# A change to a kernel

A Trainium2 kernel in raw Bass. Each change is traced through the code before it is run; then its result is given, and at the end why.

## The inputs

From the reference program:

~~~python
D_MODEL = 1024
BATCH = 1
SEQ = 256
DEPTH = 1
HEAD_DIM = 64
DILATED_GROUPS = ((128, 1), (512, 4), (2048, 16))
N_DIL = len(DILATED_GROUPS)
HEADS_PER_GROUP = 8
N_ATTN_HEADS = N_DIL * HEADS_PER_GROUP
ATTN_WIDTH = N_ATTN_HEADS * HEAD_DIM
ATTN_OUT_WIDTH = HEADS_PER_GROUP * HEAD_DIM
ATTN_BLOCK = 128
N_REL_BUCKETS = 32
REL_MAX_DISTANCE = 2048
D_INNER = 2 * D_MODEL
SSM_HEAD_DIM = 64
N_SSM_HEADS = D_INNER // SSM_HEAD_DIM
N_SSM_GROUPS = 4
HEADS_PER_SSM_GROUP = N_SSM_HEADS // N_SSM_GROUPS
D_STATE = 128
CONV_WIDTH = 4
SSD_CHUNK = 128
XBC_WIDTH = D_INNER + 2 * N_SSM_GROUPS * D_STATE
N_BRANCHES = 2
D_FF = -(-8 * D_MODEL // (3 * 256)) * 256
IN_PROJ_WIDTH = 3 * ATTN_WIDTH + D_INNER + XBC_WIDTH + N_SSM_HEADS + N_BRANCHES * D_MODEL
EPS = 1e-6
DEPTH_2 = 2
GRID_W = 64
CTX_LEN = 256
Q_BLOCK = 128
D_FF_2 = 2816
N_MOD = 9
ROPE_BASE = 10000.0
NEG = -1e30
A_HEADS = 8
A_KV_HEADS = 2
A_WINDOW = 128
B_HEADS = 4
B_V_DIM = 2 * HEAD_DIM
C_HEADS = 8
C_V = 64
def setup_inputs(seed=0):
    out = dict(first_inputs(seed))
    for name, value in second_inputs(seed + 1).items():
        if name != "x":
            out[name + "_2"] = value
    return out
def setup_inputs(seed=0):
    import zlib
    import numpy as np
    out = dict(_drawn_inputs(seed))
    spreads = {}
    factors = {'norm1_w': 3.155,
     'conv_b': 3.896,
     'ssm_norm_w': 5.359,
     'norm2_w': 4.305,
     'final_norm_w': 2.841,
     'a_q_norm_2': 8.0,
     'a_k_norm_2': 8.0,
     'a_sink_2': 8.0,
     'b_q_norm_2': 8.0,
     'b_k_norm_2': 8.0,
     'b_lambda_q1_2': 64.0,
     'b_lambda_k1_2': 64.0,
     'b_lambda_q2_2': 8.0,
     'b_lambda_k2_2': 8.0,
     'b_sub_norm_2': 6.444,
     'c_q_a_norm_2': 8.0,
     'c_kv_a_norm_2': 8.0,
     'c_w_uq_2': 3.077,
     'c_q_nope_norm_2': 8.0,
     'c_q_rope_norm_2': 8.0,
     'c_k_nope_norm_2': 8.0,
     'c_k_rope_norm_2': 8.0,
     'd_q_norm_2': 27.624,
     'd_k_norm_2': 30.631,
     'd_rpb_2': 41.036}
    for name, (base, spread) in spreads.items():
        noise = np.random.default_rng([zlib.crc32(name.encode()), seed]).standard_normal(out[name].shape)
        drawn = base * np.exp(spread * noise) if base else spread * noise
        out[name] = jnp.asarray(drawn.astype(out[name].dtype))
    for name, factor in factors.items():
        out[name] = (out[name] * factor).astype(out[name].dtype)
    return out
~~~

## The kernel

This version passes the check below. Parts that the changes do not touch are left out, as marked.

~~~python
from contextlib import ExitStack
import numpy as np
import concourse.bass as bass
from concourse import mybir
ALU = mybir.AluOpType
ACT = mybir.ActivationFunctionType
F32 = mybir.dt.float32
F32R = mybir.dt.float32r
AX = mybir.AxisListType
P = 128
S = 256
NT = S // P
D = 1024
KD = D // P
HD = 64
# ... lines 16 to 19 left out
NG = len(DILATIONS)
# ... lines 21 to 41 left out
SIDE = 4
WT = 512
TW = 256
MOD_BANK = 3
MOD_W = 2 * P
# ... lines 47 to 49 left out
ARENA = 26112
# ... lines 51 to 101 left out
    where, at = {}, 0
# ... lines 103 to 130 left out
def build(nc, W, consts, where, out):
    with ExitStack() as ctx:
        def sb(name, *free):
            return ctx.enter_context(nc.sbuf_tensor(name, [P, *free], F32))
        def sem(name):
            return ctx.enter_context(nc.semaphore(name))
# ... lines 137 to 144 left out
        arena = ctx.enter_context(nc.sbuf_tensor("arena", [P, ARENA], F32))
        def at(start, *free):
            n = int(np.prod(free))
            assert start + n <= ARENA
            names = " ".join("abc"[:len(free)])
            return arena[:, start:start + n] if len(free) == 1 else arena[:, start:start + n].rearrange(
                f"p ({names}) -> p {names}", **dict(zip("abc", free)))
# ... lines 152 to 157 left out
        resid = sb("resid", KD, 2 * S)
# ... lines 159 to 162 left out
        small = sb("small", 704)
        rstd = sb("rstd", 2 * S)
        squares = sb("squares", 2, 2 * S)
        cond = sb("cond", KD, 32)
        psum = ctx.enter_context(nc.psum_tensor("psum", [P, 8, 512], F32))
# ... lines 168 to 178 left out
        ident = C("ident")
# ... lines 180 to 199 left out
        te, ve, se, ge = nc.tensor, nc.vector, nc.scalar, nc.gpsimd
# ... lines 201 to 298 left out
        class LinearT(Stream):
# ... lines 300 to 322 left out
            def evac_scalar(self, act, step, i):
                b, part = divmod(i, self.per)
                if part == self.per - 1:
                    act.wait_ge(used, self.first + i + 1)
                    for n, t in enumerate(self.tiles):
                        g = b * len(self.tiles) + n
                        se.activation(self.dest[:, t, b * self.width:(b + 1) * self.width],
                                      psum[:, self.bank(g), 0:self.width], self.func).then_inc(evac_act, 1)
# ... lines 331 to 367 left out
        class Norm(Stage):
# ... lines 369 to 392 left out
            def scalar(self, act, step, i):
                if self.squares_at is not None:
                    for k in range(KD):
                        for event in self.have(k):
                            act.wait_ge(*event)
                        se.activation(self.squares_at[:, k, :], resid[:, k, self.a], ACT.Square).then_inc(norm_av, 1)
# ... lines 399 to 415 left out
            def vector(self, dve, step, i):
# ... lines 417 to 421 left out
                dest = resid if self.in_place else normed_raw
# ... lines 423 to 475 left out
        TOK, CTX, ALL = slice(0, S), slice(S, 2 * S), slice(0, 2 * S)
# ... lines 477 to 502 left out
        dta = small[:, 384:384 + NT * SH]
        a_exp = small[:, 448:448 + SH]
        dt_tmp = small[:, 512:512 + NT * SH]
        dt_raw = small[:, 576:576 + NT * SH].rearrange("p (t h) -> p t h", t=NT)
        la_t = squares[0:SH, 1, 0:S]
        group_rstd = rstd
        class Setup(Stage):
            def sync(self, sp, i):
                sp.dma_start(resid[:, :, TOK], W["x"]).then_inc(tokens_in, 16)
# ... lines 512 to 517 left out
                sp.dma_start(small[0:N_BUCKETS, 0:NG * HG], W["rel_bias"]).then_inc(rel_in, 16)
# ... lines 519 to 542 left out
        class Modulation(Stage):
# ... lines 544 to 547 left out
            def at(self, i):
                r, k = divmod(i, KD // 4 + 1)
                return self.first + r, 4 * k - 4
# ... lines 551 to 567 left out
            def tensor(self, pe, i):
# ... lines 569 to 572 left out
                elif k < 0:
                    pe.wait_ge(mod_rows, r)
                    for b in range(MOD_W // P):
                        last = te.transpose(psum[:, MOD_BANK, MOD_W + b * P:MOD_W + (b + 1) * P],
                                            mod_rows_sb[:, (r - 1) % 2, b * P:(b + 1) * P], ident)
# ... lines 578 to 598 left out
            def vector(self, dve, step, i):
                r, k = self.at(i)
                nb = MOD_W // P
                if k < 0 and i > 0:
# ... lines 603 to 605 left out
                    src = psum[:, MOD_BANK, MOD_W:2 * MOD_W].rearrange("p (b g s) -> p b g s", b=nb, g=4)[:, :, :, 0:2]
                    bias = col("b_mod", m, 4 * nb).rearrange("p (g b o) -> p b g o", b=nb, o=1)
                    ve.tensor_tensor(new, src, bias.to_broadcast([P, nb, 4, 2]), ALU.add).then_inc(mod_read, 1)
# ... lines 609 to 618 left out
        class RelRows(Stage):
# ... lines 620 to 625 left out
            def tensor(self, pe, i):
                pe.wait_ge(rel_in, 32)
                te.matmul(psum[0:NG * HG, SIDE, 0:TOEP], small[0:N_BUCKETS, 0:NG * HG],
# ... lines 629 to 671 left out
        class DtChain(Stage):
# ... lines 673 to 692 left out
            def vector(self, dve, step, i):
                if i == 0:
                    dve.wait_ge(*bank_free[self.stage.group + 1])
                    step(ve.tensor_tensor(dt_raw, dt_raw, row("dt_bias").rearrange("p (o h) -> p o h", o=1)
                                          .to_broadcast([P, NT, SH]), ALU.add))
# ... lines 698 to 703 left out
                    for t in range(NT):
# ... lines 705 to 712 left out
        class StateProducts(Stage):
            n = SG
            def tensor(self, pe, i):
# ... lines 716 to 718 left out
                for t in range(NT):
# ... lines 720 to 728 left out
        class TurnX(Stage):
            n = NT * KI // 4
            def tensor(self, pe, i):
# ... lines 732 to 737 left out
                for j in range(4):
                    last = te.transpose(psum[:, SIDE + i % 4, j * P:(j + 1) * P],
                                        conv[:, 4 * q + j, t * P:(t + 1) * P], ident)
# ... lines 741 to 752 left out
        class Scan(Stage):
            n = SH // 2 + 2
            def tensor(self, pe, i):
                if i < SH // 2:
# ... lines 757 to 761 left out
                    for j in range(2):
                        h = 2 * i + j
                        last = te.matmul(psum[:, SIDE + i % 2, j * S:(j + 1) * S],
                                         ident[0:SH, h:h + 1].to_broadcast([SH, P]), la_t, start=True, stop=True)
# ... lines 766 to 815 left out
        class Gating(Stage):
# ... lines 817 to 831 left out
            def scalar(self, act, step, i):
# ... lines 833 to 842 left out
                if i == SG:
                    load_tables()
                    for half in range(2):
                        act.wait_ge(gate_ms, half + 1)
                        r = (rstd[:], squares[:, 0, :])[half]
# ... lines 848 to 853 left out
            def vector(self, dve, step, i):
# ... lines 855 to 860 left out
                if i == SG:
                    for half in range(2):
                        dve.wait_ge(gate_sum, 2 * half + 2)
                        r = (rstd[:], squares[:, 0, :])[half]
                        ve.tensor_scalar(r, psum[:, SIDE + 2 + half, :], 1.0 / GW, EPS, ALU.mult, ALU.add
                                         ).then_inc(gate_ms, 1)
                if i > SG:
# ... lines 868 to 870 left out
                    r = (rstd[:], squares[:, 0, :])[g // 2][:, g % 2 * S:g % 2 * S + S]
# ... lines 872 to 905 left out
        class Attention1(Stage):
            n = NT * HG + 2
            def __init__(self):
                self.stat = small[:, 128:128 + 12].rearrange("p (b n) -> p b n", b=3)
            def tiles(self, u):
                return NG * (u // HG + 1)
            def tensor(self, pe, i):
                if i < NT * HG:
                    self.scores(pe, i)
                if 1 <= i <= NT * HG:
# ... lines 916 to 919 left out
                    for j in range(self.tiles(u)):
                        last = te.transpose(psum[:, SIDE + 2 + j // 4, j % 4 * P:(j % 4 + 1) * P],
                                            scores1[:, u % 2, j * P:(j + 1) * P], ident)
# ... lines 923 to 925 left out
            def scores(self, pe, u):
# ... lines 927 to 950 left out
            def scalar(self, act, step, i):
                if i < NT * HG:
                    act.wait_ge(a1_max, i + 1)
                    s, stat = scores1[:, i % 2, 0:self.tiles(i) * P], self.stat[:, i % 3, :]
                    se.activation(s, s, ACT.Exp, bias=stat[:, 0:1], scale=-1.0, accum_out=stat[:, 1:2]
                                  ).then_inc(a1_exp, 1)
                if 1 <= i <= NT * HG:
# ... lines 958 to 965 left out
            def vector(self, dve, step, i):
                if i < NT * HG:
                    t, h = divmod(i, HG)
                    w, stat = (t + 1) * P, self.stat[:, i % 3, :]
# ... lines 970 to 973 left out
                    src = psum[:, SIDE:SIDE + 2, :].rearrange("p b n -> p (b n)")[:, 0:NG * w]
                    ve.tensor_tensor_reduce(scores1[:, i % 2, 0:NG * w].rearrange("p (g n) -> p g n", g=NG),
                                            src.rearrange("p (g n) -> p g n", g=NG), bias, -1.0, 3e38,
                                            ALU.add, ALU.min, stat[:, 0:1]).then_inc(a1_max, 1)
                if i >= 2:
                    u = i - 2
                    t, h = divmod(u, HG)
                    total = self.stat[:, u % 3, 1:2]
# ... lines 982 to 986 left out
        class TurnAttention1(Stage):
            n = 2
            def tensor(self, pe, i):
                pe.wait_ge(a1_out, NT * HG)
                for m in range(2):
                    for t in range(NT):
                        last = te.transpose(psum[:, SIDE + i, m * S + t * P:m * S + (t + 1) * P],
                                            o_tok[:, t, i, m * P:(m + 1) * P], ident)
# ... lines 995 to 1005 left out
        class BranchGate(LinearF):
            def __init__(self, weights, dest, nth):
                super().__init__(weights, KD, KD, normed, TOK, dest)
                self.nth = nth
            def evac_scalar(self, act, step, i):
                super().evac_scalar(act, step, i)
                if i == self.n - 1:
                    act.wait_ge(*bank_free[self.group + KD - 1])
                    se.activation(self.dest, self.dest, ACT.Sigmoid).then_inc(gate_done, 1)
# ... lines 1015 to 1025 left out
        class AttnBranch(LinearF):
            def __init__(self):
                super().__init__(W["w_attn_branch"], 4, KD, attn1, TOK, None, evacs=["evac_dve"] * KD)
                self.x = [t[:, 0:4, CTX] for t in normed]
# ... lines 1030 to 1047 left out
        class LoadContext(Stage):
            def sync(self, sp, i):
                sp.wait_ge(merged_ready, KD)
                sp.wait_ge(mod_read, MOD_ROUNDS)
                sp.dma_start(resid[:, :, CTX], W["ctx"]).then_inc(ctx_in, 16)
        class Turn(Stage):
# ... lines 1054 to 1057 left out
            def tensor(self, pe, i):
                for n, tile in enumerate(self.tiles):
                    k = tile.shape[1]
                    last = te.transpose(psum[0:k, n // self.each, (n % self.each) * P:(n % self.each + 1) * P],
                                        tile, ident)
# ... lines 1063 to 1073 left out
        TT = 2 * NT
# ... lines 1075 to 1077 left out
        def beside(base, side, per=1):
            merged_steps, side = [], list(side)
            for j, step in enumerate(base):
                merged_steps.append(step)
                for _ in range(per):
                    if side and side[0][0] <= j:
                        merged_steps.append(side.pop(0)[1])
# ... lines 1085 to 1087 left out
        class HeadItem:
            def __init__(self, x, heads, width, needs, to=None, gain=None, turn=None):
                self.x, self.heads, self.width, self.needs = x, heads, width, needs
                self.to, self.gain, self.turn = to if to is not None else x, gain, turn
        class HeadNorms(Stage):
            def __init__(self, items, space):
                self.items, self.n = items, len(items) + 2
                self.base = take("heads", len(items))
                self.space = space
                self.stat = small[:, 576:576 + 24].rearrange("p (b n) -> p b n", b=3)
            def done(self, j):
                return hn_done, self.base + j + 1
            def slot(self, j):
                it, b = self.items[j], (self.base + j) % 3
                return (self.space[:, b, 0:it.heads * it.width].rearrange("p (h d) -> p h d", h=it.heads),
                        self.stat[:, b, 0:it.heads])
            def scalar(self, act, step, i):
                if i < len(self.items):
                    it = self.items[i]
                    act.wait_ge(*it.needs)
# ... lines 1108 to 1110 left out
                if 1 <= i <= len(self.items):
                    _, stat = self.slot(i - 1)
                    act.wait_ge(hn_ms, self.base + i)
                    step(se.activation(stat, stat, ACT.Ln))
                    se.activation(stat, stat, ACT.Exp, scale=-0.5).then_inc(hn_rstd, 1)
            def vector(self, dve, step, i):
                if i >= 2:
                    self.apply(dve, step, i - 2)
                if i < len(self.items):
                    sq, stat = self.slot(i)
                    dve.wait_ge(hn_sq, self.base + i + 1)
                    step(ve.tensor_reduce(stat, sq, AX.X, ALU.add))
                    ve.tensor_scalar(stat, stat, 1.0 / self.items[i].width, EPS, ALU.mult, ALU.add
                                     ).then_inc(hn_ms, 1)
            def apply(self, dve, step, j):
                it, (rot, stat) = self.items[j], self.slot(j)
                shape = [P, it.heads, it.width]
                dve.wait_ge(hn_rstd, self.base + j + 1)
                r = stat.rearrange("p (h o) -> p h o", o=1).to_broadcast(shape)
# ... lines 1130 to 1138 left out
                q = it.width // 4
                for axis in range(2):
                    for half in range(2):
                        a, b = (2 * axis + half) * q, (2 * axis + 1 - half) * q
                        s = sin[:, a:a + q].rearrange("p (o d) -> p o d", o=1).to_broadcast([P, it.heads, q])
# ... lines 1144 to 1149 left out
        class GainTables(Stage):
            def __init__(self, gains, cos, sin, width, tables):
                self.gains, self.cos, self.sin, self.width, self.tables = gains, cos, sin, width, tables
            def vector(self, dve, step, i):
                w, q = self.width, self.width // 4
                for gain, (gcos, gsin) in zip(self.gains, self.tables):
                    g = row(gain).rearrange("p (o d) -> p o d", o=1)
                    cos, sin = (C(t).rearrange("p (t d) -> p t d", t=NT) for t in (self.cos, self.sin))
                    ve.tensor_tensor(gcos, cos, g.to_broadcast([P, NT, w]), ALU.mult)
                    for axis in range(2):
                        for half in range(2):
                            a, b = (2 * axis + half) * q, (2 * axis + 1 - half) * q
                            ve.tensor_tensor(gsin[:, :, a:a + q], sin[:, :, a:a + q],
                                             g[:, :, b:b + q].to_broadcast([P, NT, q]), ALU.mult)
                ve.drain().then_inc(tables_ready, 1)
        tn_mm, tn_hi, tn_done = sem("turned_ready"), sem("turned_hi_copied"), sem("turned_copied")
        class TurnItem:
            def __init__(self, tiles, needs, out, scale=1.0, pair=False):
                self.tiles, self.needs, self.out, self.scale, self.pair = tiles, needs, out, scale, pair
        class Turns(Stage):
# ... lines 1170 to 1178 left out
            def tensor(self, pe, i):
                it = self.items[i]
                for event in it.needs:
# ... lines 1182 to 1184 left out
                for j, tile in enumerate(it.tiles):
                    last = te.transpose(psum[0:tile.shape[1], TURN_BANK, j * P:(j + 1) * P], tile, ident)
                last.then_inc(tn_mm, 1)
            def scalar(self, act, step, i):
# ... lines 1189 to 1191 left out
                src = self.psum(it)
                if len(out.shape) == 3:
                    src = src.rearrange("p (a n) -> p a n", a=out.shape[1])
                se.activation(out, src, ACT.Copy, scale=it.scale).then_inc(tn_hi if it.pair else tn_done, 1)
            def vector(self, dve, step, i):
                it = self.items[i]
                if it.pair:
                    dve.wait_ge(tn_hi, self.hi0 + sum(a.pair for a in self.items[:i]) + 1)
                    hi, lo = it.out
                    src = self.psum(it)
                    if len(lo.shape) == 3:
                        src = src.rearrange("p (a n) -> p a n", a=lo.shape[1])
                    ve.scalar_tensor_tensor(out=lo, in0=src, scalar=it.scale, in1=hi.bitcast(F32),
                                            op0=ALU.mult, op1=ALU.subtract).then_inc(tn_done, 1)
        aa_scores, aa_max, aa_exp, aa_probs, aa_turned, aa_copied, aa_copied2, aa_pv, aa_out = (
            sem("pair_" + n) for n in ("scores_ready", "max_ready", "exp_ready", "probs_ready", "probs_turned",
                                       "turned_copied", "second_turned_copied", "values_ready", "values_read"))
        class Pair:
            def __init__(self, maps, bias, values, out, needs=(), minus_sink=None, lam=None, rows=None):
                self.rows = rows
                self.maps, self.bias, self.values, self.out = maps, bias, values, out
                self.needs, self.minus_sink, self.lam = needs, minus_sink, lam
# ... lines 1214 to 1223 stand in the diff
                    if u.lam is not None:
                        joint += 1
                    else:
                        single += 1
                    u.probs = (aa_probs, joint) if u.lam is not None else (aa_exp, self.base + units.index(u) + 1)
                    u.second = (aa_copied2, single)
                    u.read = (aa_max if u.bias is not None else aa_exp, self.base + units.index(u) + 1)
                counts["joint"], counts["single"] = joint, single
            def tensor(self, pe, i):
                if i < len(self.units):
                    u = self.units[i]
                    for event in u.needs:
                        pe.wait_ge(*event)
                    if i >= 2:
                        pe.wait_ge(*self.units[i - 2].read)
# ... lines 1239 to 1243 left out
                            at0 += keys.shape[1]
                    if u.rows is not None:
                        turn, rows = u.rows
                        for n in range(2):
# ... lines 1248 to 1255 stand in the diff
                        pe.wait_ge(*self.units[j - 1].second)
# ... lines 1257 to 1266 stand in the diff
                        pe.wait_ge(aa_out, self.base + j)
                    at0 = 0
                    for n, values in enumerate(u.values):
                        for k, v in enumerate(values):
                            last = te.matmul(psum[:, 6, at0:at0 + v.shape[1]], self.turned[:, j % 2, n, k * P:(k + 1) * P],
                                             v, start=(k == 0), stop=(k == len(values) - 1))
                        at0 += values[0].shape[1]
# ... lines 1274 to 1290 stand in the diff
                    w = len(u.values[0]) * P
                    se.copy(self.turned[:, j % 2, 0, 0:w], psum[:, 4, 0:w]).then_inc(aa_copied, 1)
            def vector(self, dve, step, i):
                if i < len(self.units):
# ... lines 1295 to 1310 stand in the diff
                        src = psum[:, 6, at0:at0 + dest.shape[1]]
# ... lines 1312 to 1341 stand in the diff
                    return
                step(ve.reciprocal(stat[:, 2:4], stat[:, 2:4]))
                step(ve.tensor_tensor(stat[:, 3:4], stat[:, 3:4], u.lam, ALU.mult))
                step(ve.tensor_scalar(s[:, 1, 0:u.width], s[:, 1, 0:u.width], stat[:, 3:4], None, ALU.mult))
                ve.scalar_tensor_tensor(out=s[:, 0, 0:u.width], in0=s[:, 0, 0:u.width], scalar=stat[:, 2:3],
                                        in1=s[:, 1, 0:u.width], op0=ALU.mult, op1=ALU.subtract
                                        ).then_inc(aa_probs, 1)
        BK, BV, AK, AV, BQ, AQ = 0, 512, 1024, 1152, 1280, 1792
        ab = at(0, TT, 2304)
# ... lines 1351 to 1364 stand in the diff
        class Lambda(Stage):
            def scalar(self, act, step, i):
                load_tables()
                act.wait_ge(lam_dots, 1)
                se.activation(lam_tmp, lam_tmp, ACT.Exp).then_inc(lam_ready, 1)
            def vector(self, dve, step, i):
                ve.tensor_scalar(minus_sink.rearrange("p (h s) -> p s h", s=2),
                                 row("sink").rearrange("p (s h) -> p s h", s=2), -1.0, None, ALU.mult)
                for n, (a, b) in enumerate((("lq1", "lk1"), ("lq2", "lk2"))):
                    step(ve.tensor_tensor(lam_prod[:, n, :], row(a), row(b), ALU.mult))
                ve.tensor_reduce(lam_tmp, lam_prod, AX.X, ALU.add).then_inc(lam_dots, 1)
# ... lines 1376 to 1382 left out
        def heads_of(a, t, start, heads):
            return a[:, t, start:start + heads * HD].rearrange("p (h d) -> p h d", d=HD)
        def ab_pairs(t, needs):
            ctx_only = t >= NT
            keys = slice(S, 2 * S) if ctx_only else slice(0, 2 * S)
            key_tiles = range(NT, TT) if ctx_only else range(TT)
            mine, b_units, a_units = slice(t * P, (t + 1) * P), [], []
            for h in range(4):
                rows = [slice(0, HD), slice(HD, P)]
                b_units.append(Pair([(q2[a, h, mine], [k2[a, h, keys]]) for a in rows], None,
                                    [[ab[:, kt, BV + h * P:BV + (h + 1) * P] for kt in key_tiles]],
                                    [ab[:, t, BQ + h * P:BQ + (h + 1) * P]], lam=lam, needs=needs if h == 0 else ()))
                bias = no_mask if ctx_only else mask(t)
                a_units.append(Pair([(q2[a, 4 + h, mine], [k2[a, 4, keys]]) for a in rows], bias,
# ... lines 1397 to 1403 left out
        class SubNorm(Stage):
            n = 2
            def __init__(self, t, after):
# ... lines 1407 to 1409 left out
                self.r, self.fits, self.total, self.few = (
                    small[:, 600 + 16 * self.base + 4 * k:604 + 16 * self.base + 4 * k] for k in range(4))
            def scalar(self, act, step, i):
                if i == 0:
# ... lines 1414 to 1416 left out
                    se.activation(sub_sq, self.y, ACT.Square, scale=2.0 ** -20).then_inc(sub_squares, 1)
# ... lines 1418 to 1421 left out
            def vector(self, dve, step, i):
                largest = float(np.finfo(np.float32).max) * 2.0 ** -40
                y = self.y.rearrange("p (h d) -> p h d", h=4)
                if i == 0:
                    dve.wait_ge(sub_squares, self.base + 1)
                    step(ve.tensor_reduce(self.total, sub_sq.rearrange("p (h d) -> p h d", h=4), AX.X, ALU.add))
# ... lines 1428 to 1441 left out
        cq = at(0, NT, QR)
        ckr = at(1536, TT, KVR + ROPE)
        dq = at(2688, NT, 512)
        dk = at(3712, TT, 512)
        dv = at(5760, TT, 512)
        head_space_cd = at(7808, 3, QR)
        ckv_t = split_at("ckv_t", (10112, 11136), 2, 512)
        cq_t = split_at("cq_t", (12160, 13696), 6, S)
        dq_t = at(15232, 4, S)
# ... lines 1451 to 1457 stand in the diff
        turned_cd = at(10112, 2, 2, 512)
# ... lines 1459 to 1465 stand in the diff
        class SpreadKeys(Stage):
            def __init__(self, after):
                self.after = after
# ... lines 1469 to 1474 left out
        class GridLoad(Stage):
            n = NT * 4
# ... lines 1477 to 1488 left out
                                                  [[1, GRID_W], [RPB_PAD, ROWS], [1, GRID_W]])).then_inc(bias_in, 16)
        def grid_pairs(t, needs):
            mine, units = slice(t * P, (t + 1) * P), []
# ... lines 1492 to 1498 stand in the diff
        def mla_pairs(t, needs):
            mine, units = slice(t * P, (t + 1) * P), []
            for j in range(4):
# ... lines 1502 to 1508 stand in the diff
            def sync(self, sp, i):
                sp.wait_ge(stage_end, 3 * sum(meet for _, meet in segments))
                sp.dma_start(out[0].rearrange("(t p) n -> p t n", p=P), result).then_inc(out_done, 16)
# ... lines 1512 to 1527 left out
        mod_ring0 = [t[:, k:k + 4, CTX] for t in (resid, normed_raw, under_hi) for k in (0, 4)]
        mod_ring1 = [at(17408 + MOD_CHUNK * s, 4, MOD_W) for s in range(MOD_RING)]
        segments.append(([
# ... lines 1531 to 1534 left out
        segments.append(([
# ... lines 1536 to 1543 left out
        last_norm = Norm(TOK, lambda k, s: col("final", k), None, into=resid)
        segments.append(([
            ([attn_branch, mixer_out, norm2, *ffn0, last_norm], 0, 1),
            ([LoadContext()], 0.1, 0.2),
            ([Modulation(1, mod_ring1, (a1_max, NT * HG))], 0.1, 0.95),
        ], 0))
        def alone(*stages):
            segments.append(([([stage], 0, 1) for stage in [Merged(steps_of(*stages))]], 1))
# ... lines 1552 to 1571 left out
        ab_main = follows(norm, *[
            LinearT(W[name], KD, width, normed, tiles, ab[:, :, start:start + cols_n])
            for tiles, name, width, start, cols_n in (
# ... lines 1575 to 1589 left out
        heads = HeadNorms(head_items, head_space)
        def turn_two(start, m, tiles, need, dest, scale=1.0):
            return TurnItem([ab[:, t, start + (m + j) * P:start + (m + j + 1) * P] for j in range(2) for t in tiles],
                            [heads.done(need)], dest, scale)
        side_of = {x_t: TOK, ctx_t: CTX}
        turn_items = []
        for tiles, first_head in ((ctx_t, 0), (x_t, 4)):
            turn_items += [turn_two(BK, m, tiles, first_head + 1, k2[:, m:m + 2, side_of[tiles]]) for m in (0, 2)]
            turn_items += [TurnItem([ab[:, t, AK:AK + P] for t in tiles], [heads.done(first_head + 3)],
                                    k2[:, 4, side_of[tiles]])]
        for tiles, first_head in ((x_t, 8), (ctx_t, 12)):
            for start, need, m0 in ((BQ, first_head + 1, 0), (AQ, first_head + 3, 4)):
                turn_items += [turn_two(start, m, tiles, need, q2[:, m0 + m:m0 + m + 2, side_of[tiles]], HD ** -0.5)
                               for m in (0, 2)]
        turns = Turns(turn_items)
        h_steps, t_steps = steps_of(heads), steps_of(turns)
        side = [(10 + j, h_steps[j]) for j in range(4)]
        side += [(14, h_steps[4]), (15, h_steps[5])] + [(16, s) for s in t_steps[0:3]]
        side += [(20, h_steps[6]), (20, h_steps[7])]
        side += [(24, h_steps[8]), (24, h_steps[9])] + [(25, s) for s in t_steps[3:6]]
        side += [(28, h_steps[10]), (28, h_steps[11]), (30, h_steps[12]), (30, h_steps[13])]
        side += [(32, s) for s in t_steps[6:10]]
# ... lines 1612 to 1616 left out
        units = []
        for t in range(TT):
            units += ab_pairs(t, first_needs if t == 0 else [turns.done(13)] if t == NT else [])
        attend = Attend(units, s_ab, turned_ab)
        subs = [SubNorm(t, (aa_out, attend.base + 8 * t + 4)) for t in range(TT)]
        out_items = []
        for t in range(TT):
            for m in (4, 0):
                at0 = AQ if m == 0 else BQ
                need = (aa_out, attend.base + 8 * t + 8) if m == 0 else (sub_done, t + 1)
                out_items.append(TurnItem([ab[:, t, at0 + j * P:at0 + (j + 1) * P] for j in range(4)], [need],
# ... lines 1628 to 1631 left out
        side = [(3 + n, step) for n, step in enumerate(h_steps[14:18])]
        side += [(7 + n // 2, step) for n, step in enumerate(t_steps[10:14])]
# ... lines 1634 to 1636 left out
        alone(Merged(beside(steps_of(attend), side, per=2)))
# ... lines 1638 to 1647 left out
        cd_main = follows(norm, *[
            LinearT(W[name], KD, width, normed, tiles, dest)
            for tiles, name, width, dest in (
# ... lines 1651 to 1659 left out
        def whole(a, t, start, width):
            return a[:, t, start:start + width].rearrange("p (h d) -> p h d", h=1)
# ... lines 1662 to 1672 left out
        heads = HeadNorms(head_items, head_space_cd)
# ... lines 1674 to 1680 left out
        spread = SpreadKeys(heads.done(9))
        turn_items = [TurnItem([cq[:, t, m * P:(m + 1) * P] for t in x_t], [heads.done(1)],
                               [part[:, m, :] for part in cq_t], col("cq_norm", m), pair=True) for m in range(QR // P)]
        turn_items += [TurnItem([ckr[:, t, m * P:(m + 1) * P] for t in range(TT)], [heads.done(7)],
                                [part[:, m, :] for part in ckv_t], col("ckv_norm", m), pair=True) for m in range(KVR // P)]
        turn_items += [TurnItem([dq[:, t, (m + j) * P:(m + j + 1) * P] for j in range(2) for t in x_t], [heads.done(11)],
                                dq_t[:, m:m + 2, :], HD ** -0.5) for m in (0, 2)]
        turn_items += [TurnItem([dk[:, t, m * P:(m + 1) * P] for t in range(TT)], [heads.done(15)], dk_t[:, m, :])
                       for m in range(4)]
        turn_items += [TurnItem([mq[:, t, (h + j) * MQ:(h + j + 1) * MQ] for j in range(2) for t in x_t], [mla_heads.done(3)],
                                mq_t[0:MQ, h:h + 2, :], MQ ** -0.5) for h in range(0, 8, 2)]
        for tiles, dest, need in ((x_t, mk_x, 5), (ctx_t, mk_c, 7)):
            turn_items += [TurnItem([mk[:, t, (h + j) * MQ:(h + j + 1) * MQ] for j in range(2) for t in tiles],
                                    [mla_heads.done(need), (kr_spread, 1)], dest[0:MQ, h:h + 2, :]) for h in range(0, 8, 2)]
        first_needs = [bank_free[-1 - n] for n in range(BANKS)] + [(bias_in, grid_load.landed)]
        base = counts["turns"]
        units = grid_pairs(0, first_needs + [(tn_done, base + 14)]) + grid_pairs(1, [])
# ... lines 1698 to 1704 stand in the diff
        u_kv_x.ready = lambda k: turns.done(6 + k)
        h_steps, t_steps = steps_of(heads), steps_of(turns)
        side = [(j, h_steps[n]) for n, j in enumerate((6, 7, 10, 10, 11, 11))]
        side += [(12, t_steps[0]), (12, t_steps[1]), (13, t_steps[2]), (13, t_steps[3])]
        side += [(14, h_steps[6]), (14, h_steps[7]), (14, t_steps[4]), (15, h_steps[8]), (15, h_steps[9]), (15, t_steps[5])]
        side += [(18, h_steps[10]), (18, h_steps[11]), (19, t_steps[6]), (20, t_steps[7])]
        side += [(22, h_steps[12]), (22, h_steps[13]), (24, t_steps[8]), (24, t_steps[9])]
        side += [(26, h_steps[14]), (26, h_steps[15]), (27, h_steps[16]), (27, h_steps[17])]
        side += [(28 + n, t_steps[10 + n]) for n in range(4)]
        m_steps = steps_of(mla_heads)
        side += [(36 + n, m_steps[n]) for n in range(4)] + [(40, m_steps[4]), (40, m_steps[5])]
        side += [(41, (spread, 0)), (41, m_steps[6]), (42, t_steps[14]), (42, t_steps[15]), (42, m_steps[7])]
        base_steps = beside(steps_of(*cd_main[1:]), [(2 * n, step) for n, step in enumerate(steps_of(grid_load))])
        places = [n for n, (stage, _) in enumerate(base_steps) if stage is not grid_load]
        side = [(places[j], step) for j, step in side]
        alone(norm, Merged(beside(base_steps, side, per=2)))
# ... lines 1721 to 1727 stand in the diff
        chain[0].ready = lambda k: turns.done(29)
        norm = modulated(1, 6, 7, TOK)
        alone(*chain, norm, *ffn(W["w_gu21"], W["w_down21"], KF, TOK, hidden_x, (1, 8), norm))
        alone(Turn([resid[:, k, t * P:(t + 1) * P] for t in range(NT) for k in range(KD)],
                   lambda b: se.copy(result[:, b // 2, (b % 2) * 512:(b % 2 + 1) * 512], psum[:, b, :])))
        segments.append(([([Store()], 0, 1)], 0))
        plan, met = [], 0
        for tracks, meet in segments:
            met += meet
            plan.append((woven(tracks), met if meet else 0))
# ... lines 1738 to 1770 left out
def t_tiles(w, width, each=None):
    k, m = w.shape
    each = each or min(k // P, SLOT // width)
    a = w.reshape(k // (each * P), each, P, m // width, width)
    return a.transpose(3, 0, 2, 1, 4).reshape(-1, P, each * width)
# ... lines 1776 to 1846 left out
~~~

## The check

Each version is built for the chip and then run in the instruction-level simulator with its race detector on. The run must end, and the outputs must be finite and agree with the reference within bounds. A version can fail by a data race, a semaphore race, a deadlock, NaN or inf, wrong values, a read of memory that it has not written, or a refusal by the build. The simulator fills memory that was never written with NaN and refuses most reads of bytes that still belong to an earlier tile.

## Change 1, to the kernel above

~~~diff
--- before.py
+++ after.py
@@ -1214,10 +1214,10 @@
                 self.width = sum(keys.shape[1] for keys in maps[0][1])
         class Attend(Stage):
             def __init__(self, units, s, turned):
-                self.units, self.n = units, len(units) + 3
+                self.units, self.n = units, len(units) + 4
                 self.s, self.turned = s, turned
                 self.base = take("pairs", len(units))
-                self.stat = small[:, 128:128 + 16].rearrange("p (b n) -> p b n", b=4)
+                self.stat = small[:, 128:128 + 20].rearrange("p (b n) -> p b n", b=5)
                 self.joint0 = take("joint", 0)
                 joint, single = take("joint", 0), take("single", 0)
                 for u in units:
@@ -1248,8 +1248,8 @@
                             last = te.matmul(psum[:, 2 * (i % 2) + n, 0:rows[n].shape[1]], turn, rows[n],
                                              start=False, stop=True)
                     last.then_inc(aa_scores, 1)
-                if 2 <= i < len(self.units) + 2:
-                    j, u = i - 2, self.units[i - 2]
+                if 3 <= i < len(self.units) + 3:
+                    j, u = i - 3, self.units[i - 3]
                     pe.wait_ge(*u.probs)
                     if j >= 1:
                         pe.wait_ge(aa_copied, self.base + j)
@@ -1257,10 +1257,10 @@
                     for n in range(len(u.values)):
                         for k in range(len(u.values[n])):
                             last = te.transpose(psum[:, 4 + n, k * P:(k + 1) * P],
-                                                self.s[:, j % 3, n, k * P:(k + 1) * P], ident)
+                                                self.s[j % 4][:, n, k * P:(k + 1) * P], ident)
                     last.then_inc(aa_turned, 1)
-                if i >= 3:
-                    j, u = i - 3, self.units[i - 3]
+                if i >= 4:
+                    j, u = i - 4, self.units[i - 4]
                     pe.wait_ge(aa_copied, self.base + j + 1)
                     pe.wait_ge(*u.second)
                     if j >= 1:
@@ -1274,17 +1274,17 @@
                     last.then_inc(aa_pv, 1)
             def scalar(self, act, step, i):
                 if i < len(self.units):
-                    u, stat = self.units[i], self.stat[:, i % 4, :]
+                    u, stat = self.units[i], self.stat[:, i % 5, :]
                     act.wait_ge(aa_max, self.base + i + 1)
                     w = u.width + (u.minus_sink is not None)
                     for n in range(2):
-                        s = self.s[:, i % 3, n, 0:w]
+                        s = self.s[i % 4][:, n, 0:w]
                         src, scale = (s, -1.0) if u.bias is not None else (psum[:, 2 * (i % 2) + n, 0:w], 1.0)
                         last = se.activation(s, src, ACT.Exp, bias=stat[:, n:n + 1], scale=scale,
                                              accum_out=stat[:, 2 + n:3 + n])
                     last.then_inc(aa_exp, 1)
-                if 2 <= i < len(self.units) + 2:
-                    j, u = i - 2, self.units[i - 2]
+                if 3 <= i < len(self.units) + 3:
+                    j, u = i - 3, self.units[i - 3]
                     act.wait_ge(aa_turned, self.base + j + 1)
                     if j >= 2:
                         act.wait_ge(aa_pv, self.base + j - 1)
@@ -1295,16 +1295,16 @@
                     self.maxima(dve, i)
                 if 1 <= i <= len(self.units):
                     self.weights(dve, step, i - 1)
-                if 2 <= i < len(self.units) + 2:
-                    j, u = i - 2, self.units[i - 2]
+                if 3 <= i < len(self.units) + 3:
+                    j, u = i - 3, self.units[i - 3]
                     if len(u.values) == 2:
                         dve.wait_ge(aa_turned, self.base + j + 1)
                         if j >= 2:
                             dve.wait_ge(aa_pv, self.base + j - 1)
                         w = len(u.values[1]) * P
                         ve.tensor_copy(self.turned[:, j % 2, 1, 0:w], psum[:, 5, 0:w]).then_inc(aa_copied2, 1)
-                if i >= 3:
-                    j, u = i - 3, self.units[i - 3]
+                if i >= 4:
+                    j, u = i - 4, self.units[i - 4]
                     dve.wait_ge(aa_pv, self.base + j + 1)
                     at0 = 0
                     for n, dest in enumerate(u.out):
@@ -1312,30 +1312,30 @@
                         if u.lam is not None:
                             last = ve.tensor_copy(dest, src)
                         else:
-                            last = ve.tensor_scalar(dest, src, self.stat[:, j % 4, 2 + n:3 + n], None, ALU.mult)
+                            last = ve.tensor_scalar(dest, src, self.stat[:, j % 5, 2 + n:3 + n], None, ALU.mult)
                         at0 += dest.shape[1]
                     last.then_inc(aa_out, 1)
             def maxima(self, dve, i):
-                u, stat = self.units[i], self.stat[:, i % 4, :]
+                u, stat = self.units[i], self.stat[:, i % 5, :]
                 dve.wait_ge(aa_scores, self.base + i + 1)
-                if i >= 3:
-                    dve.wait_ge(aa_turned, self.base + i - 2)
+                if i >= 4:
+                    dve.wait_ge(aa_turned, self.base + i - 3)
                 if u.bias is None:
                     ve.tensor_reduce(stat[:, 0:2], psum[:, 2 * (i % 2):2 * (i % 2) + 2, 0:u.width], AX.X, ALU.max,
                                      negate=True).then_inc(aa_max, 1)
                     return
                 if u.minus_sink is not None:
-                    ve.tensor_copy(self.s[:, i % 3, :, u.width:u.width + 1],
+                    ve.tensor_copy(self.s[i % 4][:, :, u.width:u.width + 1],
                                    u.minus_sink.rearrange("p (n o) -> p n o", o=1))
                 for n in range(2):
                     first = 3e38 if u.minus_sink is None else u.minus_sink[:, n:n + 1]
-                    s, scores = self.s[:, i % 3, n, 0:u.width], psum[:, 2 * (i % 2) + n, 0:u.width]
+                    s, scores = self.s[i % 4][:, n, 0:u.width], psum[:, 2 * (i % 2) + n, 0:u.width]
                     if len(u.bias.shape) == 3:
                         s, scores = (a.rearrange("p (m k) -> p m k", k=S) for a in (s, scores))
                     last = ve.tensor_tensor_reduce(s, scores, u.bias, -1.0, first, ALU.add, ALU.min, stat[:, n:n + 1])
                 last.then_inc(aa_max, 1)
             def weights(self, dve, step, i):
-                u, stat, s = self.units[i], self.stat[:, i % 4, :], self.s[:, i % 3]
+                u, stat, s = self.units[i], self.stat[:, i % 5, :], self.s[i % 4][:]
                 dve.wait_ge(aa_exp, self.base + i + 1)
                 if u.lam is None:
                     step(ve.reciprocal(stat[:, 2:4], stat[:, 2:4]))
@@ -1351,14 +1351,14 @@
         q2 = at(9216, 8, 512)
         k2 = at(13312, 5, 512)
         head_space = at(15872, 3, 512)
-        s_ab = at(17408, 3, 2, 516)
-        turned_ab = at(20504, 2, 2, 512)
-        turn_tables = at(22552, 8, NT, HD)
-        sub_sq = at(23576, 512)
+        s_ab = [at(17408 + 1032 * n, 2, 516) for n in range(4)]
+        turned_ab = at(21536, 2, 2, 512)
+        turn_tables = at(23584, 8, NT, HD)
+        sub_sq = at(24608, 512)
         lam = small[:, 104:105]
         lam_tmp = small[:, 106:108]
         minus_sink = small[:, 108:116]
-        lam_prod = arena[:, 23576:23576 + 2 * HD].rearrange("p (n d) -> p n d", n=2)
+        lam_prod = arena[:, 24608:24608 + 2 * HD].rearrange("p (n d) -> p n d", n=2)
         rope64, rope32 = ("cos64", "sin64"), ("cos32", "sin32")
         tables64 = {g: (turn_tables[:, 2 * n], turn_tables[:, 2 * n + 1]) for n, g in enumerate(("aq", "ak", "bq", "bk"))}
         lam_dots, lam_ready = sem("lambda_dots_ready"), sem("lambda_exp_ready")
@@ -1451,7 +1451,7 @@
         dk_t = at(16256, 4, 512)
         grid_rows = at(18304, 8, NT, S)
         tables32 = {g: [at(22528 + 128 * n + 64 * m, NT, ROPE) for m in range(2)] for n, g in enumerate(("cqr", "ckr"))}
-        s_cd = at(22784, 3, 2, 512)
+        s_cd = [squares, *(at(22784 + 1024 * n, 2, 512) for n in range(3))]
         kr = at(25856, TT, ROPE)
         mq = at(0, NT, 8 * MQ)
         kv = at(1536, TT, 1024)
@@ -1459,7 +1459,10 @@
         mk = at(12160, TT, 8 * MQ)
         mq_t = normed_raw[:, :, CTX]
         mk_x, mk_c = under_hi[:, :, CTX], at(7808, 8, S)
-        o_grid, o_mla = squares, at(0, NT, 512)
+        o_grid = resid[:, 0:4, CTX].rearrange("p (t k) n -> p t k n", t=NT)
+        o_mla = resid[:, 4:8, CTX].rearrange("p (t k) n -> p t k n", t=NT)
+        def two_heads(o, t, j):
+            return o[:, t, j // 2, j % 2 * P:(j % 2 + 1) * P]
         def head_parts(a, t, pitch, start, width):
             return a[:, t, :].rearrange("p (h d) -> p h d", d=pitch)[:, :, start:start + width]
         kr_spread = sem("rotated_keys_spread")
@@ -1492,7 +1495,7 @@
             for j in range(4):
                 units.append(Pair([(dq_t[a, j, mine], [dk_t[a, j, :]]) for a in (slice(0, HD), slice(HD, P))], mask(2),
                                   [[dv[:, kt, h * HD:(h + 1) * HD] for kt in range(TT)] for h in (2 * j, 2 * j + 1)],
-                                  [o_grid[:, t, h * HD:(h + 1) * HD] for h in (2 * j, 2 * j + 1)],
+                                  [two_heads(o_grid, t, j)[:, n * HD:(n + 1) * HD] for n in range(2)],
                                   needs=needs if j == 0 else (),
                                   rows=(C("mirror64"), [grid_rows[:, h, t, :] for h in (2 * j, 2 * j + 1)])))
             return units
@@ -1502,7 +1505,7 @@
                 heads = (2 * j, 2 * j + 1)
                 units.append(Pair([(mq_t[0:MQ, h, mine], [mk_x[0:MQ, h, :], mk_c[0:MQ, h, :]]) for h in heads], None,
                                   [[kv[:, kt, h * P + HD:(h + 1) * P] for kt in range(TT)] for h in heads],
-                                  [o_mla[:, t, h * HD:(h + 1) * HD] for h in heads], needs=needs if j == 0 else ()))
+                                  [two_heads(o_mla, t, j)[:, n * HD:(n + 1) * HD] for n in range(2)], needs=needs if j == 0 else ()))
             return units
         result = at(0, NT, D)
         class Store(Stage):
@@ -1698,7 +1701,7 @@
         units += mla_pairs(0, [(tn_done, base + 26)]) + mla_pairs(1, [])
         attend = Attend(units, s_cd, turned_cd)
         for o, m, t, unit in ((o_grid, 4, 0, 4), (o_grid, 4, 1, 8), (o_mla, 0, 0, 12), (o_mla, 0, 1, 16)):
-            turn_items.append(TurnItem([o[:, t, j * P:(j + 1) * P] for j in range(4)], [(aa_out, attend.base + unit)],
+            turn_items.append(TurnItem([two_heads(o, t, j) for j in range(4)], [(aa_out, attend.base + unit)],
                                        [n[:, m:m + 4, t * P:(t + 1) * P] for n in normed], pair=True))
         turns = Turns(turn_items)
         u_q.ready = lambda k: turns.done(k)
@@ -1721,7 +1724,7 @@
         segments[-1] = (segments[-1][0], 0)
         side = [(0, m_steps[8]), (0, m_steps[9]), (0, t_steps[16]), (1, t_steps[17])]
         side += [(1 + n // 2, t_steps[18 + n]) for n in range(8)]
-        side += [(7, t_steps[26]), (11, t_steps[27]), (15, t_steps[28]), (18, t_steps[29])]
+        side += [(7, t_steps[26]), (11, t_steps[27]), (15, t_steps[28]), (19, t_steps[29])]
         alone(Merged(beside(steps_of(attend), side, per=4)))
         segments[-1] = (segments[-1][0], 0)
         chain = [IntoResid(W["w_cd_out"], KD, normed, TOK, (1, 5))]
~~~

### Trace

1. Hunks in order.
 - `Attend.__init__`: `n` becomes len+4; `stat` becomes 5 slots of 4 in `small[:, 128:148]`.
 - `tensor`: transposes move to unit i-3 (banks 4, 5), read `self.s[j % 4]`; value products move to unit i-4 (bank 6).
 - `scalar`: stat slot i%5, score slot i%4, turned copy for unit i-3.
 - `vector`: second copy for i-3, output read for i-4.
 - `maxima`, `weights`: four score slots, the `aa_turned` wait one unit later.
 - ab layout: `s_ab` is a list of four APs; `turned_ab`, `turn_tables`, `sub_sq`, `lam_prod` move up by 1032.
 - cd layout: `s_cd` is `squares` plus three arena slots; `o_grid`, `o_mla` move to `resid[..., CTX]`; `two_heads` indexes them.
 - `grid_pairs`, `mla_pairs`, out turn items use `two_heads`.
 - The last cd side turn moves from 18 to 19.

2. Score slot reuse. Unit i writes slot i%4, last used by unit i-4. `maxima` does `dve.wait_ge(aa_turned, self.base + i - 2)` before, `base + i - 3` now, under `i >= 4`. At i=4 it waits base+1: unit 0 turned. At i=9 it waits base+6: unit 5 turned, slot 1. At i=15, base+12: unit 11, slot 3. For `bias is None` the slot's first writer is the ScalarE exp, which follows `act.wait_ge(aa_max, self.base + i + 1)`, given only after that DVE wait. The increment sits on the transpose itself, and matmuls complete in program order by the Trainium skill's TensorE page, so the reads are over.

3. Stat slots. Unit i writes slot i%5; the last reader of unit i-5 is the output `tensor_scalar` with `self.stat[:, j % 5, ...]`, j=i-4 at step i, hence unit i-5 at step i-1, earlier on the DVE queue. At i=5, slot 0: unit 0 was read at step 4. ScalarE writes elements 2:4 only after `aa_max` of unit i, which follows that read. With four slots and the extra lag, unit 4's accumulators could overwrite unit 0's; five slots close this.

4. PSUM reuse. Bank pair 2*(i%2) is governed by `units[i-2].read`, unchanged. For banks 4 and 5 at unit j, PE waits `aa_copied` at base+j and `units[j-1].second`, expressed in j. Bank 6 waits `aa_out` at base+j for unit j-1. `turned[:, j % 2]` is rewritten only after `aa_pv` base+j-1, unit j-2 done. All relations follow j, so shifting the lag leaves them intact.

5. Does the added lag make a cycle? Step 4: PE scores unit 4, turns unit 1 and multiplies unit 0. `aa_copied` for unit 0 came in ACT step 3, and that needs `aa_turned` 1 from PE step 3. DVE step 4 `maxima(4)` needs `aa_turned` base+1, also PE step 3. Then `weights(3)` needs ACT step 3. The second copy of unit 1, where it has two value lists, needs PE step 4's transposes, which need the exp of unit 1, ACT step 1. Then unit 0's output needs PE's products of step 4. Step 10 repeats this with units 10, 7, 6. Every dependence goes to an earlier step or to an earlier part of the same step.

6. Tail. For 16 units n is 20. Step 18 turns unit 15 (`i < 19`) and multiplies unit 14; step 19 multiplies and reads unit 15. For 32 units n is 36, and step 35 handles unit 31. Nothing indexes past the list.

7. ab arena in elements: slots start at 17408, 18440, 19472, 20504, and the last ends at 21536. `turned_ab` 2048 to 23584; tables 8*2*64 = 1024 to 24608; `sub_sq` to 25120; `lam_prod` 128 within it. All lie under 26112. `head_space` ends at 15872+1536 = 17408, the start of slot 0. The `mod_ring1` extent depends on `MOD_RING`, left out, as do the streams of the earlier segments; no printed line shows an overlap with the moved tables.

8. Slot width: the ab sink column needs w = 513 at most, inside 516. For cd `minus_sink` is absent, so w = 512, inside `squares` shape [P, 2, 512]. `self.s[i % 4][:]` works for both a tensor and an AP. Cd arena slots cover 22784 to 25856, where `kr` starts: no overlap.

9. `squares` as slot 0. First write: `maxima(0)` by DVE, after `aa_scores`, incremented by a PE matmul later than the norm's matmuls over squares. Could side steps `m_steps[8]`, `m_steps[9]` use it? The `HeadNorms` space `head_space_cd` has three slots of 768 = 2304 elements, more than the 1024 of `squares`. Stat scratch is `small[:, 576:600]`. The gating and scan users belong to earlier segments. Later, `IntoResid` writes `squares` behind its own matmuls, which wait `turns.done(29)`, whose source is unit 15's output, after the last slot 0 transposes. The old `o_grid` alias of `squares` is gone from every printed use.

10. `resid[:, 0:4, CTX]` is [P, 4, 256], rearranged to [P, 2, 2, 256]. `two_heads(o, t, j)` for j=3 gives `o[:, t, 1, 128:256]`. Head 2j+n lands at j*128 + n*64, as before: j=2, n=1 gives row 1, 64:128, old offset 320. The transposes read the same [P, 128] tiles. `o_mla` uses rows 4 to 7, disjoint.

11. Is the context half of `resid` dead then? The printed successors are `IntoResid(... TOK ...)`, `modulated(1, 6, 7, TOK)`, `ffn(... TOK ...)` and the final `Turn` over `t*P` for t in 0, 1: all tokens only. The cd projections read `normed`, whose norm has read resid long before. `mq_t` and `mk_x` already overwrite other CTX halves. `mod_ring0` belongs to the first part. Lines 1662 to 1680 are left out, so another user there cannot be excluded. Each transposed tile is fully written by both heads before `aa_out` of its unit count.

12. Cd side turns. Need 4: unit 3, output at step 7, placed at 7. Need 8: step 11, placed at 11. Need 12: step 15, placed at 15. Need 16: step 19, placed at 19. `beside` appends a side step after base step j, so PE passes its products of that step before it waits on `aa_out`. At the old 18 PE would have blocked before step 19; the move closes that. `t_steps[18:26]` start at 1 and are placed by step 4, ahead of unit 8's need of `base + 26`.

13. Ab side turns. `SubNorm` needs base+8t+4, now given at step 8t+7, and the second turn base+8t+8, at 8t+11; for t=3 that is step 35. Their positions are in lines 1634 to 1636, left out and not altered. A turn placed one step early would block PE before its products. The printed entries before them end at 8, so t=0's cannot pop before 8 unless listed out of order, later than step 7. For t=3 nothing printed decides whether the place is 34 or later.

14. `small[:, 144:148]` is newly claimed. Printed neighbours are 0:24, 104:116, 128:140, 384 and up, 576:600 and 600 and up; none overlaps.

15. Weighing: the lag, four slots, five stats, both layouts and the cd side steps close. The riskiest new access is slot 0 in `squares`, closed by `aa_scores` at first write and by `dve.wait_ge(aa_turned, self.base + i - 3)` at reuse. The remaining exposure is the unseen placing of the ab side steps, which would deadlock if tight, and unseen users of `resid` CTX. The forecast is a pass.

Verdict before the run: it passes the check (chance of passing: 74 in 100).

### Result

The version passed the check. It also gave the right result on a Trainium2 chip.

## Why change 1 passed

A near version deadlocked:

~~~text
DeadlockException: Deadlock detected!
simulate(): machine quiescent with 23 timeline(s) still parked — deadlock:
  core 0 I-1352: parked on SemWait { wait: SyncWait { sync_type: semaphore, id: 108, ant_name: Some("weights_used"), wait_mode: sem_ge_imm, wait_value: Some(474), wait_reg: None }, receive_overhead_ns: 0 }
  core 0 I-15651: parked on SemWait { wait: SyncWait { sync_type: semaphore, id: 203, ant_name: Some("pair_values_read"), wait_mode: sem_ge_imm, wait_value: Some(48), wait_reg: None }, receive_overhead_ns: 12 }
[cut]
~~~

From that version to this one:

~~~diff
--- before.py
+++ after.py
@@ -1725,5 +1725,5 @@
         side = [(0, m_steps[8]), (0, m_steps[9]), (0, t_steps[16]), (1, t_steps[17])]
         side += [(1 + n // 2, t_steps[18 + n]) for n in range(8)]
-        side += [(7, t_steps[26]), (11, t_steps[27]), (15, t_steps[28]), (18, t_steps[29])]
+        side += [(7, t_steps[26]), (11, t_steps[27]), (15, t_steps[28]), (19, t_steps[29])]
         alone(Merged(beside(steps_of(attend), side, per=4)))
         segments[-1] = (segments[-1][0], 0)
~~~

The easiest place to break was the last side turn of the second `Attend`. A unit is now multiplied at `j, u = i - 4, self.units[i - 4]`, so unit 15's value product is issued at base step 19. `beside` appends a side step after base step j (`merged_steps.append(step)` comes first). The turn needs `(aa_out, attend.base + 16)`. The first `Attend` took 32 units (4 tiles of 8), so the base is 32 and the wait is for 48.

The near version had the four-unit lag but `(18, t_steps[29])`. PE then waits for `pair_values_read` 48 after step 18, ahead of its own products for unit 15. DVE gives increment 48 only after `dve.wait_ge(aa_pv, self.base + j + 1)` for that unit, so neither moves. The message shows `I-15651` parked on `pair_values_read` with value 48, likely PE's wait. `I-1352`, on `weights_used`, is likely a follower. With `(19, t_steps[29])` the products are issued first.

The other three turns needed no move: units 3, 7 and 11 are read at steps 7, 11 and 15, where their turns stand. The rule is from the code: an in-order queue must not wait on a result of work it has yet to issue. Slot and statistic reuse is kept by `dve.wait_ge(aa_turned, self.base + i - 3)` and the five-slot `stat`.

The trace in hindsight. The forecast was right. Step 12 decided it: it placed need 16 at step 19 and said that at 18 PE "would have blocked before step 19", which is the near version's deadlock. Steps 2 and 3 closed the score and statistic slots.

Steps 7, 9, 11 and 13 rested partly on left-out lines. The pass settles, for this kernel in the simulator, the two doubts kept open in step 15: the unprinted places of the first `Attend`'s side turns, and unprinted users of the context half of `resid`. The chip run also gave the right result, though one right run does not prove an ordering.

To carry over. When a pipeline's lag grows by a step, recompute for every interleaved step the base step that issues the work behind its wait, and check that the step stands after it on the same in-order queue.
